# A change to a kernel

A Trainium2 kernel in Tile for eight cores. Each change is traced through the code before it is run; then its result is given, and at the end why.

## The inputs

From the reference program:

~~~python
D_MODEL = 1024
BATCH = 1
SEQ = 512
DEPTH = 1
ATTN_HEADS = 8
ATTN_HEAD_DIM = 64
ATTN_QK = ATTN_HEADS * 2 * ATTN_HEAD_DIM
ATTN_V = ATTN_HEADS * 2 * ATTN_HEAD_DIM
Q_BLOCK = 128
REL_BUCKETS = 32
REL_MAX_DIST = 128
SSM_EXPAND = 2
SSM_INNER = SSM_EXPAND * D_MODEL
SSM_HEAD_DIM = 64
SSM_HEADS = SSM_INNER // SSM_HEAD_DIM
SSM_GROUPS = 8
SSM_HEADS_PER_GROUP = SSM_HEADS // SSM_GROUPS
SSM_STATE = 128
SSM_CONV = 4
SSM_CHUNK = 128
SSM_CONV_DIM = SSM_INNER + 2 * SSM_GROUPS * SSM_STATE
FFN_DIM = ((8 * D_MODEL // 3 + 127) // 128) * 128
FFN_CONV = 3
N_BRANCHES = 2
IN_PROJ_SIZES = (ATTN_QK, ATTN_QK, ATTN_V, SSM_INNER, SSM_CONV_DIM, 2 * SSM_HEADS, N_BRANCHES * D_MODEL)
IN_PROJ_DIM = 2 * ATTN_QK + ATTN_V + SSM_INNER + SSM_CONV_DIM + 2 * SSM_HEADS + N_BRANCHES * D_MODEL
RMS_EPS = 1e-6
kernel_name = "hybrid_diffattn_bissd_convglu"
~~~

The reference program's inputs, by name, type and shape, before any split over the cores:

~~~text
x: bfloat16 [1, 512, 1024]
norm1_w: bfloat16 [1, 1024]
w_in: bfloat16 [1, 1024, 11328]
q_norm_w: bfloat16 [1, 64]
k_norm_w: bfloat16 [1, 64]
rel_bias: bfloat16 [32, 8]
lambda_q1: bfloat16 [1, 64]
lambda_k1: bfloat16 [1, 64]
lambda_q2: bfloat16 [1, 64]
lambda_k2: bfloat16 [1, 64]
subln_w: bfloat16 [1, 128]
w_attn_out: bfloat16 [1, 1024, 1024]
ssm_conv_w: bfloat16 [1, 4, 4096]
ssm_conv_b: bfloat16 [1, 4096]
dt_bias_f: bfloat16 [1, 32]
a_log_f: bfloat16 [1, 32]
dt_bias_b: bfloat16 [1, 32]
a_log_b: bfloat16 [1, 32]
d_skip: bfloat16 [1, 32]
ssm_norm_w: bfloat16 [1, 2048]
w_ssm_out: bfloat16 [1, 2048, 1024]
w_out: bfloat16 [1, 1024, 1024]
norm2_w: bfloat16 [1, 1024]
w_ffn_up: bfloat16 [1, 1024, 5632]
ffn_conv_w: bfloat16 [1, 3, 5632]
ffn_conv_b: bfloat16 [1, 5632]
w_ffn_down: bfloat16 [1, 2816, 1024]
~~~

## The kernel

This version passes the check below. Parts that the changes do not touch are left out, as marked.

~~~python
import re
from contextlib import ExitStack
import numpy as np
import ml_dtypes
import concourse.bass as bass
from concourse import mybir
from concourse.replica_groups import get_cc_xor_peer_info
AX = ("core_a", "core_b", "hbm")
FP = mybir.dt.float32
BF = mybir.dt.bfloat16
HF = mybir.dt.float16
ACT = mybir.ActivationFunctionType
ALU = mybir.AluOpType
EPS = 1e-6
LAMBDA_INIT = 0.8 - 0.6 * 1.0
GROUP = [list(range(8))]
GATE_V = 2
PAIRS = [(0, 0), (0, 1), (1, 0), (0, 2), (1, 1), (2, 0)]
BIAS = {
    "dsk": -152.0,
    "warm_y": -986.7,
    "norm10": 41.0,
    "norm11": 49.3,
    "norm12": 237.3,
    "norm13": 205.4,
    "bias0": -194.4,
    "vectors0": 481.2,
    "qk0": 196.5,
    "qk1": 117.7,
    "vdt0": 22.9,
    "attention0": 162.4,
    "attend0": -82.1,
    "gates0": -154.5,
    "skip_lambda0": -143.8,
    "warm0": -159.7,
    "late_vectors0": 34.8,
    "conv1": 3.6,
    "zproj0": 6.7,
    "ssd0": -35.9,
    "phase0": 77.1,
    "late_weights0": -49.2,
    "conv0": 23.4,
    "phase1": -22.8,
    "bias_read0": 34.3,
    "weights30": -238.0,
    "conv3": 207.0,
    "conv2": -63.1,
    "ffn0": 27.5,
    "down0": -79.4,
    "outproj0": -381.1,
    "cb_b0": -18.3,
    "ffn_consts0": -277.5,
    "zproj1": 27.2,
    "weights20": 117.1,
    "states0": -7.3,
    "ynorm0": 106.0,
    "": 99.9,
    "decays0": 210.2,
    "phase3": -58.6,
    "phase2": 53.4,
}
def input_shard_spec():
    return {
        "rel_bias": (None, AX),
        "dt_bias_f": (None, AX),
        "dt_bias_b": (None, AX),
        "a_log_f": (None, AX),
        "a_log_b": (None, AX),
        "d_skip": (None, AX),
        "ssm_norm_w": (None, AX),
    }
def _bucket_onehot():
    d = np.arange(1024) - 511
    n = np.abs(d)
    b = np.minimum(n, 8)
    for t in (12, 16, 23, 32, 46, 64, 91):
        b = b + (n >= t)
    b = b + np.where(d > 0, 16, 0)
    return (np.arange(32)[:, None] == b[None, :]).astype(ml_dtypes.bfloat16)
def _constants():
    i = np.arange(128)
    r, c = i[:, None], i[None, :]
    mats = [r == c, r > c, r < c, r <= c, r >= c, np.ones((128, 128)), (r // 64) == (c // 64)]
    return np.concatenate([np.asarray(m, dtype=np.float32) for m in mats], axis=1).astype(ml_dtypes.bfloat16)
class _Ref:
    def __init__(self, vt, chain, idx):
        self.vt, self.chain, self.idx = vt, chain, idx
    def __getitem__(self, key):
        k = key if isinstance(key, tuple) else (key,)
        p = k[0] if isinstance(k[0], slice) else slice(None)
        lo = 0 if p.start is None else p.start
        hi = self.vt.shape[0] if p.stop is None else p.stop
        q = slice(lo // 32, -(-hi // 32)) if (lo, hi) != (0, self.vt.shape[0]) else slice(None)
        return _Ref(self.vt, self.chain + [("get", k)], self.idx[(q,) + k[1:]])
    def rearrange(self, pattern, **sizes):
        left, right = (s.strip() for s in pattern.split("->"))
        toks = lambda s: [g.strip("()").split() for g in re.findall(r"\([^)]*\)|\S+", s)]
        shape, names = [], []
        for g, n in zip(toks(left), self.idx.shape):
            known = 1
            for a in g:
                known *= sizes.get(a, 1)
            for a in g:
                shape.append(sizes[a] if a in sizes and len(g) > 1 else n // known if len(g) > 1 else n)
                names.append(a)
        r = toks(right)
        idx = self.idx.reshape(shape).transpose([names.index(a) for g in r for a in g])
        out, i = [], 0
        for g in r:
            n = 1
            for _ in g:
                n *= idx.shape[i]
                i += 1
            out.append(n)
        return _Ref(self.vt, self.chain + [("rearrange", pattern, sizes)], idx.reshape(out))
    def unsqueeze(self, d):
        return _Ref(self.vt, self.chain + [("unsqueeze", d)], np.expand_dims(self.idx, d))
    def to_broadcast(self, shape):
        return _Ref(self.vt, self.chain + [("to_broadcast", shape)], self.idx)
    def real(self):
        ap = self.vt.tile
        for c in self.chain:
            if c[0] == "get":
                ap = ap[c[1] if len(c[1]) > 1 else c[1][0]]
            elif c[0] == "rearrange":
                ap = ap.rearrange(c[1], **c[2])
            else:
                ap = getattr(ap, c[0])(c[1])
        return ap
class _Tile(_Ref):
    def __init__(self, shape, dtype, name, tag, make, slots):
        n = max(1, shape[0] // 32)
        idx = np.arange(n * int(np.prod(shape[1:]))).reshape([n] + list(shape[1:]))
        super().__init__(self, [], idx)
        self.shape, self.dtype, self.name, self.tag, self.make, self.slots = shape, dtype, name, tag, make, slots
        self.size, self.tile, self.slot, self.uses, self.left = idx.size, None, None, [], 0
class _Op:
    def __init__(self, eng, fn, args, kw, cost, outs, ins, order=None):
        self.eng, self.calls, self.cost, self.outs, self.ins = eng, [(fn, args, kw)], cost, outs, ins
        self.deps, self.users, self.done, self.bias, self.order = {}, [], None, 0.0, order
        self.lat, self.asyn, self.hold, self.xfer, self.psums, self.kind = 0.2, False, False, None, [], None
        self.lane, self.alts, self.cols, self.load = None, None, 0, 0.0
class _Program:
    LAT = {"PE": 0.21, "ACT": 0.19, "DVE": 0.12, "POOL": 0.15, "SP": 0.0}
    def __init__(self):
        self.ops, self.access, self.tags, self.key, self.wait_pid = [], {}, {}, "", 0.0
    def record(self, op):
        same = self.ops[-1] if self.ops else None
        vt = op.outs[0].vt if op.outs else None
        if (
            op.eng == "PE" and same is not None and same.eng == "PE" and same.outs[0].vt is vt
            and not getattr(same, "closed", False)
        ):
            same.calls += op.calls
            same.cost += op.cost
            same.cols += op.cols
            same.load += op.load
            target = same
        else:
            op.i = len(self.ops)
            op.key = self.key
            self.ops.append(op)
            target = op
        for ref, w in [(r, True) for r in op.outs] + [(r, False) for r in op.ins]:
            t = ref.vt
            mask = np.zeros(t.size, bool)
            mask[ref.idx.ravel()] = True
            acc = self.access.setdefault(id(t), [])
            if not acc:
                self.first_touch(t, target)
            for o, ow, om in acc:
                if o is not target and (w or ow) and not (w and ow and o.asyn and op.asyn) and (om & mask).any():
                    target.deps[o] = True
            if w and not op.asyn:
                acc[:] = [a for a in acc if a[0] is target or (a[2] & ~mask).any()]
            acc.append((target, w, mask))
            if target not in t.uses:
                t.uses.append(target)
        return target
    def first_touch(self, t, op):
        lst = self.tags.setdefault(t.tag, [])
        lst.append(t)
        t.prev = lst[-1 - t.slots] if t.slots > 0 and len(lst) > t.slots else None
    def link(self):
        ops = self.ops
        for lst in self.tags.values():
            for t in lst:
                if t.prev is not None:
                    for u in t.uses:
                        for o in t.prev.uses:
                            if o is not u and o not in u.deps and o.i < u.i:
                                u.deps[o] = True
        phase, members, load = [], [], None
        for o in ops:
            if o.kind == "load":
                for m in members:
                    o.deps.setdefault(m, False)
                if load is not None:
                    o.deps.setdefault(load, False)
                load, members = o, []
            elif o.kind is not None:
                members.append(o)
                o.deps.setdefault(load, False)
        last = {}
        for o in ops:
            if o.order is not None:
                if o.order in last:
                    o.deps.setdefault(last[o.order], False)
                last[o.order] = o
        for o in ops:
            for d in o.deps:
                d.users.append(o)
    def run(self, t0, bias):
        ops = self.ops
        for o in reversed(ops):
            o.prio = o.cost + o.lat + max((u.prio for u in o.users), default=0.0)
        for o in ops:
            o.prio += bias.get(o.key, 0.0)
            o.wait = len(o.deps)
        psum = [t for t in self.tags.get("ps", [])]
# ... lines 221 to 229 left out
        while ready:
            best = {}
            ests = []
            for o in ready:
                est = free[o.eng]
                for d, data in o.deps.items():
                    est = max(est, d.vis if data and (d.eng != o.eng or d.asyn) else d.end + d.raw)
                if o.lane is not None and len(lanes[o.lane]) >= 8:
                    est = max(est, lanes[o.lane][-8])
                need = [r.vt for r in o.outs if r.vt.tag == "ps" and r.vt.slot is None]
                if need:
                    s = min(range(8), key=lambda k: slot_free[k])
                    if slot_free[s] == float("inf"):
                        continue
                    est = max(est, slot_free[s])
                if o.alts is not None:
                    cand = []
                    for e, fn, cost in o.alts:
# ... lines 248 to 255 left out
                b = best.get(o.eng)
                if b is None or est < b:
                    best[o.eng] = est
            assert ests, "no psum bank can be given to a ready instruction"
# ... lines 260 to 267 left out
            for r in o.outs:
                t = r.vt
                if t.tag == "ps" and t.slot is None:
                    t.slot = max(
                        (k for k in range(8) if slot_free[k] <= est), key=lambda k: slot_free[k]
                    )
                    slot_free[t.slot] = float("inf")
            if o.asyn:
                o.end = est + o.issue
                if o.xfer is not None:
                    begin = max(dma_free, o.end + o.pre)
                    dma_free = begin + o.xfer
                    o.vis = dma_free + o.post
                else:
                    o.vis = o.end + o.post
                if o.lane is not None:
                    lanes[o.lane].append(o.vis)
                if o.hold:
# ... lines 286 to 302 left out
    TICK = 8192 / 2400.0
# ... lines 304 to 316 left out
    def emit(self, order):
        for o in order:
            for fn, args, kw in o.calls:
                for r in list(args) + list(kw.values()):
                    if isinstance(r, _Ref) and r.vt.tile is None:
                        r.vt.tile = r.vt.make(r.vt)
                fix = lambda r: r.real() if isinstance(r, _Ref) else r
                fn(*[fix(a) for a in args], **{k: fix(v) for k, v in kw.items()})
class _Engine:
    def __init__(self, prog, name, eng):
        self._p, self._n, self._e = prog, name, eng
# ... lines 328 to 374 left out
    def _cost(self, fname, outs, ins, kw):
# ... lines 376 to 378 left out
        if self._n == "ACT":
            extra = sum(isinstance(kw.get(k), _Ref) for k in ("scale", "accum_out"))
            if "accum_out" in kw or isinstance(kw.get("bias"), _Ref):
                extra += 1.0
            return 1.3 if fname.startswith("preload") else n / 1400 + 0.112 + 0.093 * extra
# ... lines 384 to 399 left out
    def __init__(self, engines):
        self._engines = engines
    def __getattr__(self, fname):
        def call(*args, **kw):
            (first, name), rest = self._engines[0], self._engines[1:]
            op = getattr(first, name.get(fname, fname))(*args, **kw)
            op.alts = [(op.eng, op.calls[0][0], op.cost)]
            for e, name in rest:
                f = name.get(fname, fname)
                outs, ins = op.outs, op.ins
                op.alts.append((e._n, getattr(e._e, f), e._cost(f, outs, ins, kw)))
            return op
        return call
def kernel(tc, ins, outs):
# ... lines 414 to 418 left out
    toep_d = nc.dram_tensor("toep_scratch", [128 * 1025], BF)
    w_in = ins["w_in"][0]
    prog = _Program()
    V, A, G, T, SY = (
        _Engine(prog, n, e)
        for n, e in (("DVE", nc.vector), ("ACT", nc.scalar), ("POOL", nc.gpsimd), ("PE", nc.tensor), ("SP", nc.sync))
    )
    VG = _Either([(V, {}), (G, {})])
    AV = _Either([(A, {"copy": "copy"}), (V, {"copy": "tensor_copy"})])
    with ExitStack() as es:
        P = es.enter_context(tc.sbuf_pool(name="sb", bufs=1))
        PS = es.enter_context(tc.psum_pool(name="ps", bufs=1))
        E = mybir.EngineType
        def make_ps(t):
            return PS.tile(t.shape, t.dtype, name=t.name, tag=f"ps{t.slot}")
        def make_sb(t):
            return P.tile(t.shape, t.dtype, name=t.name, tag=t.tag)
        def make_wk(t):
            k = prog.tags[t.tag].index(t)
            return P.tile(t.shape, t.dtype, name=t.name, tag=f"{t.tag}_{k % t.slots}")
        def psum(name="ps", dtype=FP, shape=None):
            return _Tile(shape or [128, 512], dtype, name, "ps", make_ps, 0)
        def sb(shape, dtype, name, tag=None):
            return _Tile(shape, dtype, name, tag or name, make_sb, 1)
        def wtmp(shape, dtype, name, bufs=2):
            return _Tile(shape, dtype, name, "wk_" + name, make_wk, bufs)
        w1b = sb([128, 1024], BF, "w1b")
# ... lines 446 to 508 left out
        def wtile(name, n):
            return sb([128, 8, n], BF, name)
        def wcols(dst, off, n):
            prog.run_bytes = 2 * n
            SY.dma_start(
                out=dst, in_=w_in[:, bass.ds(off, n)].rearrange("(k p) n -> p k n", p=128)
            )
# ... lines 516 to 522 left out
        def weights2():
            yield 0
            wcols(wBC[:, :, 0:128], pid * 128 + 7168, 128)
            wcols(wBC[:, :, 128:256], pid * 128 + 8192, 128)
            wcols(wx[:], pid * 256 + 5120, 256)
# ... lines 528 to 542 left out
        def late_vectors():
            yield 21.0
            yield 30.0
            G.dma_start(out=vB[0:8, 0:128], in_=ins["norm2_w"][0].rearrange("(j c) -> j c", j=8))
            G.dma_start(
                out=vB[8:14, 0:352],
                in_=ins["ffn_conv_w"][0].rearrange("k (s c) -> k s c", s=2)[:, :, bass.ds(pid * 352, 352)],
            )
            G.dma_start(
                out=vB[14:16, 0:352],
                in_=ins["ffn_conv_b"][0].rearrange("(s c) -> s c", s=2)[:, bass.ds(pid * 352, 352)],
            )
        X = {}
# ... lines 556 to 561 left out
        def wd0(i, tag):
            Wd0.append(sb([128, 2, 1024], BF, f"Wd0{i}", tag))
            SY.dma_start(out=Wd0[i][:], in_=wdv[0:128, 2 * i : 2 * i + 2, :])
# ... lines 565 to 586 left out
        def tvec(src, name, cols=1):
            t = sb([128, cols, 32], FP, name)
            pt = psum("pv", BF, [128, cols, 128])
            for c in range(cols):
                T.transpose(pt[:, c, :], src[:, c * 128 : c * 128 + 128], ident)
            V.tensor_copy(t[:], pt[:, :, 0:32])
            return t
        def exchange(fn, dst, src):
            op = _Op("POOL", fn, (dst, src), {}, 0.0, [dst], [src], "exchange")
            op.asyn, op.hold, op.issue, op.pre, op.post = True, True, 0.1, 0.4, 0.35
            op.xfer = dst.idx.size // dst.idx.shape[0] * dst.vt.shape[0] * 2 / 360e3
            op.cost = op.xfer + 1.0
            prog.record(op)
        def a2a_now(dst, src):
            with tc.collective(replica_groups=GROUP, shared_outs=[dst], sems=1) as cc:
                inc = cc.remote_dma_broadcast_einops(dst, src, remote_sem=cc.sems[0], rearrange="R p S f -> S p R f")
                cc.wait_inc(cc.sems[0], inc, acquire=[dst])
        def a2a(dst, src):
            exchange(a2a_now, dst, src)
        def agn_now(*pairs):
            with tc.collective(
                replica_groups=GROUP, shared_outs=list(pairs[: len(pairs) // 2]), sems=len(pairs) // 2
            ) as cc:
                ds, xs = pairs[: len(pairs) // 2], pairs[len(pairs) // 2 :]
                incs = [
                    cc.remote_dma_broadcast_einops(d, x, remote_sem=cc.sems[i], repeat="R p f -> S p R f")
                    for i, (d, x) in enumerate(zip(ds, xs))
                ]
                for i, d in enumerate(ds):
                    cc.wait_inc(cc.sems[i], incs[i], acquire=[d])
        def agn(*pairs):
            ds, xs = [d for d, _ in pairs], [x for _, x in pairs]
            op = _Op("POOL", agn_now, (*ds, *xs), {}, 0.0, ds, xs, "exchange")
            op.asyn, op.hold, op.issue, op.pre, op.post = True, True, 0.1, 0.4, 0.35
            op.xfer = sum(d.idx.size // d.idx.shape[0] * d.vt.shape[0] for d in ds) * 2 / 360e3
            op.cost = op.xfer + 1.0
            prog.record(op)
# ... lines 624 to 627 left out
        def norm1(r):
            t = 12.0 + 0.95 * r
            yield 4 - r
            junk = wtmp([128, 1024], BF, name="junk", bufs=1)
            xn = wtmp([128, 1024], HF, name="xn", bufs=3)
            if r < 3:
                A.activation(junk[:], x_sb[:, r, :], ACT.Square, accum_out=ss[:, r : r + 1])
                V.tensor_tensor(out=xn[:], in0=x_sb[:, r, :], in1=w1b[:], op=ALU.mult)
            else:
                V.tensor_tensor_reduce(
                    out=junk[:], in0=x_sb[:, r, :], in1=x_sb[:, r, :], scale=1.0, scalar=0.0,
                    op0=ALU.mult, op1=ALU.add, accum_out=ss[:, r : r + 1],
                )
                V.tensor_tensor(out=xn[:], in0=x_sb[:, r, :], in1=w1b[:], op=ALU.mult)
            A.activation(rst[:, r : r + 1], ss[:, r : r + 1], ACT.Ln, scale=1.0 / 1024, bias=epsc[:, 0:1])
            A.activation(rst[:, r : r + 1], rst[:, r : r + 1], ACT.Exp, scale=-0.5)
            yield t + 1.0
            dr = wtmp([128, 128], HF, name="dr")
            V.tensor_scalar(out=dr[:], in0=ident, scalar1=rst[:, r : r + 1], scalar2=None, op0=ALU.mult)
            pts = []
            for hf in range(2):
                pt = psum("pt", FP, [128, 4, 128])
                for k in range(4):
                    kk = hf * 4 + k
                    T.matmul(pt[:, k, :], xn[:, kk * 128 : kk * 128 + 128], dr[:], start=True, stop=True)
                pts.append(pt)
            yield t + 1.5
            AV.copy(hT[:, 0:4, r * 128 : r * 128 + 128], pts[0][:])
            AV.copy(hT[:, 4:8, r * 128 : r * 128 + 128], pts[1][:])
        def warm():
            yield 0
            p = psum("warm")
            for i in range(10):
                T.matmul(p[:], one512[:, 0:128], one512[:], start=True, stop=True)
        def projT(w, a, n=128, split=8):
            p = psum("pp")
            for k in range(8):
                if k % split == 0 and k:
                    prog.ops[-1].closed = True
                T.matmul(p[0:n, :], w[:, k, a : a + n], hT[:, k, :], start=(k == 0), stop=(k == 7))
            return p
        def bias():
            yield 16.6
            tabb = sb([32, 128], BF, "tabb")
# ... lines 672 to 681 left out
        def bias_read():
            yield 23.0
            td = toep_d[:]
            X["Bw"] = Bw = sb([128, 896], BF, "Bw")
            SY.dma_start(out=Bw[:], in_=td[0 : 128 * 1024].rearrange("(p m) -> p m", m=1024)[:, 127:1023], reads=[toep_v])
# ... lines 687 to 694 left out
        def vectors():
# ... lines 696 to 704 left out
            for i, nm in enumerate(("B", "C", "x0", "x1")):
                yield 22.0 + i * 1.5
                for col in conv_cols[nm]:
                    VG.tensor_scalar(
                        out=dgA[:, col, :], in0=ident, scalar1=vAT[:, col : col + 1], scalar2=1.0,
                        op0=ALU.mult, op1=ALU.mult,
                    )
        def skip_lambda():
            yield 28.5
            for j in range(2):
                V.tensor_copy(dskf[0:64, j : j + 1], dsk[0:64, 2 * j : 2 * j + 1])
                V.tensor_copy(dskf[64:128, j : j + 1], dsk[64:128, 2 * j + 1 : 2 * j + 2])
                VG.tensor_scalar(
                    out=dgD[:, j, :], in0=ident, scalar1=dskf[:, j : j + 1], scalar2=1.0, op0=ALU.mult, op1=ALU.mult
                )
# ... lines 720 to 726 left out
            V.scalar_tensor_tensor(
                out=nlam[:], in0=ls[:, 1:2], scalar=-LAMBDA_INIT, in1=ls[:, 0:1], op0=ALU.add, op1=ALU.subtract
            )
        def qk(i):
            yield 18.5 + 2.1 * i
            p = projT((wq, wk)[i], 0)
            yield 20.7 + 2.1 * i
            sq = wtmp([128, 512], BF, name="sq")
            A.activation(sq[:], p[:], ACT.Square)
            yield 22.9 + 0.6 * i
            p2 = psum("pn")
            T.matmul(p2[:], blk, sq[:], start=True, stop=True)
            rs = wtmp([128, 512], FP, name="rs")
            A.activation(rs[:], p2[:], ACT.Ln, scale=1.0 / 64, bias=epsc[:, 0:1])
            A.activation(rs[:], rs[:], ACT.Exp, scale=-0.5)
            X[f"qk{i}"] = t = sb([128, 512], HF, f"qk{i}")
            V.scalar_tensor_tensor(
                out=t[:], in0=p[:], scalar=(wqk[:, 0:1] if i == 0 else 1.0), in1=rs[:], op0=ALU.mult, op1=ALU.mult
            )
        v_sb = sb([128, 4, 128], BF, "v_sb")
        dt = sb([128, 4, 8], FP, "dt")
        da = sb([128, 4, 8], BF, "da")
        def vdt():
            dtr = sb([128, 4, 8], FP, "dtr")
            for r in range(4):
# ... lines 752 to 757 left out
                yield 23.6 + 0.6 * r
                V.tensor_tensor(out=dtr[:, r, :], in0=p[:, 128:136], in1=dtb[:], op=ALU.add)
                AV.copy(v_sb[:, r, :], p[:, 0:128])
            yield 26.0
            dab = sb([128, 4, 8], FP, "dab")
            A.activation(dab[:], dtr[:], ACT.Abs)
            A.activation(dab[:], dab[:], ACT.Exp, scale=-1.0)
            A.activation(dab[:], dab[:], ACT.Ln, bias=epsc[:, 2:3])
            V.scalar_tensor_tensor(out=dt[:], in0=dtr[:], scalar=0.0, in1=dab[:], op0=ALU.max, op1=ALU.add)
            aexp = sb([128, 8], FP, "aexp")
            A.activation(aexp[:], alg[:], ACT.Exp)
# ... lines 769 to 771 left out
            )
        def silu_from(p, name, bias, n=128, tag=None):
            t = sb([128, 512], BF, name, tag)
            A.activation(t[0:n], p[0:n, :], ACT.Silu, bias=bias)
            return t
        def conv(i):
# ... lines 778 to 783 left out
            yield t + 2.2
            pad = pads[nm]
            AV.copy(pad[:, 2:514], p[:])
            yield t + 4.2
            pc = psum("pc")
            for k in range(4):
                T.matmul(pc[:], dgA[:, conv_cols[nm][k], :], pad[:, k : k + 512], start=(k == 0), stop=(k == 3))
            yield t + 5.5
            X[nm] = silu_from(pc, f"cv_{nm}", X["vAT"][:, bo : bo + 1])
        def phase(name):
            yield 0
            A.preload_act_table_set(name)
        def zproj(j):
            t = 38.6 + 2.1 * j
            yield t
            p = projT(wz, 128 * j, split=2)
            yield t + 2.2
            X[f"z{j}"] = zt = sb([128, 512], BF, f"zs{j}")
            A.activation(zt[:], p[:], ACT.Silu)
        snd_g = sb([128, 8, 2, 64], BF, "snd_g")
        rcv_g = sb([128, 8, 2, 64], BF, "rcv_g")
        def gates():
            yield 0
            for j in range(2):
                p = projT(wg, 128 * j, split=2)
                A.activation(
                    snd_g[:, :, j, :], p[:].rearrange("p (s c) -> p s c", s=8), ACT.Tanh, scale=0.5
                )
            a2a(rcv_g[:].rearrange("p r j c -> p r (j c)"), snd_g[:].rearrange("p r j c -> p r (j c)"))
        snd_o = sb([128, 8, 64], BF, "snd_o")
        rcv_o = sb([128, 8, 64], BF, "rcv_o")
        def attention():
# ... lines 816 to 823 left out
            for i in range(4):
# ... lines 825 to 836 left out
                for m in range(2):
                    lg = wtmp([128, 512], FP, name="lg", bufs=3)
                    V.tensor_tensor_reduce(
                        out=lg[:], in0=pp[m][:], in1=Bw[:, 384 - 128 * i : 896 - 128 * i], scale=1.0,
                        scalar=-3.0e38, op0=ALU.add, op1=ALU.max, accum_out=mx[:, i, m : m + 1],
                    )
                    V.tensor_scalar(
                        out=nmx[:, i, m : m + 1], in0=mx[:, i, m : m + 1], scalar1=-1.0, scalar2=None, op0=ALU.mult
                    )
                    lgs.append(lg)
                yield t + 1.6
                for m in range(2):
                    A.activation(
                        Pm[m][:, i, :], lgs[m][:], ACT.Exp, bias=nmx[:, i, m : m + 1], accum_out=sums[:, i, m : m + 1]
                    )
                yield t + 3.2
# ... lines 853 to 859 left out
        def attend():
            Pm, dgn = X["Pm"], X["dgn"]
            AT = sb([128, 4, 512], BF, "AT")
# ... lines 863 to 876 left out
            yield 48.0
            sqo = wtmp([128, 512], BF, name="sq")
            A.activation(sqo[:], pO[:], ACT.Square)
            pn = psum("pn")
            T.matmul(pn[:], ones, sqo[:], start=True, stop=True)
            rs = wtmp([128, 512], FP, name="rs")
            A.activation(rs[:], pn[:], ACT.Ln, scale=1.0 / 128, bias=epsc[:, 0:1])
            A.activation(rs[:], rs[:], ACT.Exp, scale=-0.5)
            V.scalar_tensor_tensor(
                out=snd_o[:].rearrange("p s c -> p (s c)"), in0=pO[:], scalar=wsub[:, 0:1], in1=rs[:],
                op0=ALU.mult, op1=ALU.mult,
            )
# ... lines 889 to 896 left out
        def decays():
# ... lines 898 to 913 left out
            for c in range(4):
                yield 31.0 + 2.0 * c
                pD = psum("pD")
                for d, (lh, m) in enumerate(((Us, Vf), (Ub, Vb))):
                    vd = wtmp([128, 4, 128], BF, name=f"vd{d}")
                    VG.tensor_tensor(
                        out=vd[:], in0=m.unsqueeze(1).to_broadcast([128, 4, 128]),
                        in1=da[:, c, d * 4 : d * 4 + 4].unsqueeze(2).to_broadcast([128, 4, 128]), op=ALU.mult,
# ... lines 922 to 925 left out
        S = [sb([128, 4, 256], BF, f"S{d}") for d in range(2)]
# ... lines 927 to 929 left out
        def cb_b():
            yield 34.2
            pcb = psum("pcb", FP, [128, 4, 128])
            BT, CT = X["B"], X["C"]
# ... lines 934 to 946 left out
        def ssd():
# ... lines 948 to 963 left out
            def scaled(eng, dst, w, c):
                eng.tensor_tensor(
                    out=dst, in0=xs[:, c, :].rearrange("p (h q) -> p h q", h=4),
                    in1=w.unsqueeze(2).to_broadcast([128, 4, 64]), op=ALU.mult,
                )
            yield 41.5
            for k in range(6):
                for d in range(2):
                    c, w = PAIRS[k]
                    src = (wf[:, d, (c, 3 - c)[d], :], w2[:, d, (c, 1 - c)[d], :] if c < 2 else None, w3[:, d, :])[w]
                    scaled(VG, xw[d][:, k], src, (c, 3 - c)[d])
            for c in range(4):
                yield 42.0 + 1.4 * c
                for d in range(2):
                    scaled(VG, xdt[d][:, c], dt[:, c, d * 4 : d * 4 + 4], c)
                for d in range(2):
                    M = wtmp([128, 4, 128], BF, name=f"M{d}")
                    VG.tensor_tensor(
                        out=M[:], in0=Ds[c][:], in1=cbm[d][:, c, :].unsqueeze(1).to_broadcast([128, 4, 128]),
                        op=ALU.mult,
# ... lines 984 to 990 left out
        def states():
            for n, d in ((1, 0), (1, 1), (2, 0), (2, 1), (3, 0), (3, 1)):
                yield 0
                c = n if d == 0 else 3 - n
                ps_ = psum("pstt", FP, [128, 256])
                mine = [k for k in range(6) if PAIRS[k][0] + PAIRS[k][1] + 1 == n]
                for k in mine:
                    s = (PAIRS[k][0], 3 - PAIRS[k][0])[d]
                    T.matmul(
                        ps_[:], X["Bs"][:, s, :], xw[d][:, k].rearrange("p h q -> p (h q)"),
                        start=(k == mine[0]), stop=(k == mine[-1]),
                    )
                AV.copy(S[d][:, c, :], ps_[:])
                pi = psum("pi", FP, [128, 256])
                T.matmul(pi[:], X["C"][:, c * 128 : c * 128 + 128], S[d][:, c, :], start=True, stop=True)
                yi = wtmp([128, 256], BF, name=f"yi{d}")
                V.tensor_tensor(
                    out=yi[:].rearrange("p (h q) -> p h q", h=4), in0=pi[:].rearrange("p (h q) -> p h q", h=4),
                    in1=(gf if d == 0 else gb)[:, c, :].unsqueeze(2).to_broadcast([128, 4, 64]), op=ALU.mult,
                )
                for j in range(2):
                    T.matmul(
                        X["pY"][j][:, c * 128 : c * 128 + 128], yi[:, j * 128 : j * 128 + 128], ident,
                        start=False, stop=(n == 3), skip_group_check=True,
                    )
        snd_y = sb([128, 8, 2, 64], BF, "snd_y")
        rcv_y = sb([128, 8, 2, 64], BF, "rcv_y")
        def ynorm():
            yield 0
            pY = X["pY"]
            yz = [sb([128, 512], FP, f"yz{j}") for j in range(2)]
            sqy = [wtmp([128, 512], BF, "sq") for j in range(2)]
            rs = wtmp([128, 512], FP, "rs")
            for c0, c1 in ((1, 3), (0, 1), (3, 4)):
                cs = slice(c0 * 128, c1 * 128)
                pn = psum("pn")
                for j in range(2):
                    V.tensor_tensor(out=yz[j][:, cs], in0=X[f"z{j}"][:, cs], in1=pY[j][:, cs], op=ALU.mult)
                    A.activation(sqy[j][:, cs], yz[j][:, cs], ACT.Square)
                    T.matmul(pn[:, cs], ones, sqy[j][:, cs], start=(j == 0), stop=(j == 1))
                A.activation(rs[:, cs], pn[:, cs], ACT.Ln, scale=1.0 / 256, bias=epsc[:, 0:1])
                A.activation(rs[:, cs], rs[:, cs], ACT.Exp, scale=-0.5)
                for j in range(2):
                    V.scalar_tensor_tensor(
                        out=snd_y[:, 2 * c0 : 2 * c1, j, :],
                        in0=yz[j][:, cs].rearrange("p (s c) -> p s c", c=64), scalar=wsn[:, j : j + 1],
                        in1=rs[:, cs].rearrange("p (s c) -> p s c", c=64), op0=ALU.mult, op1=ALU.mult,
                    )
            a2a(rcv_y[:].rearrange("p r j c -> p r (j c)"), snd_y[:].rearrange("p r j c -> p r (j c)"))
        def ffn_consts():
            yield 49.0
            X["vBT"] = vBT = tvec(vB, "vBT", 3)
            X["dgF"] = dgF = sb([128, 9, 128], BF, "dgF", "oneh")
            for j in range(GATE_V, 3):
                yield 56.0 + j
                for k in range(3):
                    VG.tensor_scalar(
                        out=dgF[:, k * 3 + j, :], in0=ident, scalar1=vBT[:, j, 8 + 2 * k : 9 + 2 * k], scalar2=1.0,
                        op0=ALU.mult, op1=ALU.mult,
                    )
        def outproj():
            yield 53.0
            ma = sb([128, 8, 64], FP, "ma", "S0")
            ms = sb([128, 8, 64], FP, "ms", "S1")
            mix = sb([128, 8, 64], BF, "mix", "qk0")
            for hf in range(2):
                pa = psum("pa", FP, [128, 4, 64])
                hs = slice(hf * 4, hf * 4 + 4)
                for q in range(4):
                    m = hf * 4 + q
                    for r in range(8):
                        T.matmul(
                            pa[:, q, :], Wa[:, r, m * 128 : m * 128 + 128], rcv_o[:, r, :],
                            start=(r == 0), stop=(r == 7),
                        )
                V.scalar_tensor_tensor(
                    out=ma[:, hs], in0=rcv_g[:, hs, 0, :], scalar=1.0, in1=pa[:], op0=ALU.add, op1=ALU.mult
                )
            key0, prog.key = prog.key, "warm_y"
            pw = psum("warm")
            for i in range(10):
                prog.ops[-1].closed = True
                T.matmul(pw[:], one512[:, 0:128], one512[:], start=True, stop=True, reads=[snd_y[:]])
            prog.key = key0
            for hf in range(2):
                psd = psum("psd", FP, [128, 4, 64])
                hs = slice(hf * 4, hf * 4 + 4)
                for q in range(4):
                    m = hf * 4 + q
                    for r in range(8):
                        for j in range(2):
                            T.matmul(
                                psd[:, q, :], Ws[r // 4][:, r % 4 * 2 + j, m * 128 : m * 128 + 128],
                                rcv_y[:, r, j, :], start=(r == 0 and j == 0), stop=(r == 7 and j == 1),
                            )
                V.scalar_tensor_tensor(
                    out=ms[:, hs], in0=rcv_g[:, hs, 1, :], scalar=1.0, in1=psd[:], op0=ALU.add, op1=ALU.mult
                )
                V.tensor_tensor(out=mix[:, hs], in0=ma[:, hs], in1=ms[:, hs], op=ALU.add)
            gate_t = sb([1, 2], BF, "gate_t")
            for src in (rcv_y[0:1, 0, 0, 0:2], rcv_g[0:1, 0, 0, 0:2]):
                SY.dma_start(out=gate_t[0:1, 0:2], in_=src)
            wd0(2, "AT")
            wd0(3, "wg")
            Wd1 = sb([128, 8, 1024], BF, "Wd1", "Ws0")
            Wd2 = sb([128, 8, 1024], BF, "Wd2", "Ws1")
            SY.dma_start(out=Wd1[:, 0:2, :], in_=wdv[128:256, 0:2, :])
            yield 70.0
            vBT = X["vBT"]
            X["rcv_h"] = rcv_h = sb([128, 2, 8, 4, 64], BF, "rcv_h", "hT")
            snd_h = sb([128, 2, 4, 64], BF, "snd_h", "Bs")
            sq2 = sb([128, 8, 64], BF, "sq2", "v_sb")
            X["x2b"] = x2b = sb([128, 8, 64], BF, "x2b", "qk1")
            pxs = []
            for hf in range(2):
                px = psum("px", FP, [128, 4, 64])
                for q in range(4):
                    m = hf * 4 + q
                    T.matmul(px[:, q, :], xown[:, m * 128 : m * 128 + 128], ident[:, 0:64], start=True, stop=False)
                    for k in range(8):
                        T.matmul(
                            px[:, q, :], Wo[k][:, m * 128 : m * 128 + 128], mix[:, k, :], start=False, stop=(k == 7)
                        )
                V.tensor_tensor(
                    out=snd_h[:, hf], in0=px[:],
                    in1=vBT[:, 0, hf * 4 : hf * 4 + 4].unsqueeze(2).to_broadcast([128, 4, 64]), op=ALU.mult,
                )
                A.activation(sq2[:, hf * 4 : hf * 4 + 4, :], px[:], ACT.Square)
                pxs.append(px)
            pn = psum("pn", FP, [128, 64])
            for m in range(8):
                T.matmul(pn[:], ones, sq2[:, m, :], start=(m == 0), stop=(m == 7))
            rs2 = sb([128, 64], FP, "rs2")
            X["rsa"] = rsa = sb([128, 8, 64], FP, "rsa", "xs")
            A.activation(rs2[:], pn[:], ACT.Ln, scale=1.0 / 1024, bias=epsc[:, 0:1])
            A.activation(rs2[:], rs2[:], ACT.Exp, scale=-0.5)
            agn(
                *((rcv_h[:, hf].rearrange("p r k c -> p r (k c)"), snd_h[:, hf].rearrange("p k c -> p (k c)"))
                  for hf in range(2)),
                (rsa[:], rs2[:]),
            )
            gate_f = sb([1, 2], FP, "gate_f")
            SY.dma_start(out=gate_f[0:1, 0:2], in_=rs2[0:1, 0:2])
            for r in range(2, 8, 2):
                SY.dma_start(out=Wd1[:, r : r + 2, :], in_=wdv[128:256, r : r + 2, :])
            for r in range(0, 8, 2):
                SY.dma_start(out=Wd2[0:96, r : r + 2, :], in_=wdv[256:352, r : r + 2, :])
            X["Wd"] = [
                [Wd0[r // 2][:, r % 2, :] for r in range(8)],
                [Wd1[:, r, :] for r in range(8)],
                [Wd2[0:96, r, :] for r in range(8)],
            ]
            for hf in range(2):
                AV.copy(x2b[:, hf * 4 : hf * 4 + 4, :], pxs[hf][:])
            A.preload_act_table_set("silu_and_others")
        def ffn():
            yield 0
            rcv_h, Wup, dgF, vBT = X["rcv_h"], X["Wup"], X["dgF"], X["vBT"]
            tiles = [(j, s, 128 if j < 2 else 96) for j in range(3) for s in range(2)]
            pu, pads_, X["act"] = {}, {}, []
            for kh in range(2):
                for j, s, n in tiles:
                    if kh == 0:
                        pu[j, s] = psum("pu")
                    a = 352 * s + 128 * j
                    for k in range(4):
                        T.matmul(
                            pu[j, s][0:n, :].rearrange("p (r c) -> p r c", r=8), Wup[:, kh * 4 + k, a : a + n],
                            rcv_h[:, kh, :, k, :], start=(kh == 0 and k == 0), stop=(kh == 1 and k == 3),
                            skip_group_check=True,
                        )
            for j, s, n in tiles:
                pad = sb([128, 514], BF, f"padf{j}{s}", (("xdt0", "xdt1"), ("xw0", "xw1"), ("yz0", "yz1"))[j][s])
                V.memset(pad[:, 0:1], 0.0)
                V.memset(pad[:, 513:514], 0.0)
                pads_[j, s] = pad
            for j in range(3):
                n = 128 if j < 2 else 96
                for s in range(2):
                    V.tensor_tensor(
                        out=pads_[j, s][0:n, 1:513], in0=pu[j, s][0:n, :],
                        in1=X["rsa"][0:n].rearrange("p r c -> p (r c)"), op=ALU.mult,
                    )
                def taps(s, bias):
                    tap = [vBT[0:n, j, 8 + s + 2 * k : 9 + s + 2 * k] for k in range(3)]
                    pad = pads_[j, s]
                    v0 = wtmp([128, 512], FP, "lg", 3)
                    if bias is None:
                        A.activation(v0[0:n], pad[0:n, 0:512], ACT.Copy, scale=tap[0])
                    else:
                        A.activation(v0[0:n], pad[0:n, 0:512], ACT.Identity, scale=tap[0], bias=bias)
                    v1 = wtmp([128, 512], FP, "rs")
                    V.scalar_tensor_tensor(
                        out=v1[0:n], in0=pad[0:n, 1:513], scalar=tap[1], in1=v0[0:n], op0=ALU.mult, op1=ALU.add
                    )
                    v2 = wtmp([128, 512], BF, "sq") if s else wtmp([128, 512], FP, "xn", 3)
                    V.scalar_tensor_tensor(
                        out=v2[0:n], in0=pad[0:n, 2:514], scalar=tap[2], in1=v1[0:n], op0=ALU.mult, op1=ALU.add
                    )
                    return v2
                if j < GATE_V:
                    pc = taps(0, None)
                else:
                    pc = psum("pcf")
                    for k in range(3):
                        T.matmul(
                            pc[0:n, :], dgF[0:n, k * 3 + j, 0:n], pads_[j, 0][0:n, k : k + 512],
                            start=(k == 0), stop=(k == 2),
                        )
                val3 = taps(1, vBT[0:n, j, 15:16])
                sg = silu_from(pc, f"sg{j}", vBT[0:n, j, 14:15], n, ("cv_x0", "cv_x1", "cv_B")[j])
                act = sb([128, 8, 64], BF, f"act{j}", ("snd_y", "snd_g", "dgn")[j])
                V.tensor_tensor(
                    out=act[0:n].rearrange("p r c -> p (r c)"), in0=sg[0:n], in1=val3[0:n], op=ALU.mult
                )
                rcv_a = sb([128, 8, 64], BF, f"rcv_a{j}", ("cv_C", "zs0", "zs1")[j])
                a2a(rcv_a[0:n], act[0:n])
                X["act"].append(rcv_a)
        def down():
            yield 0
            pd = [psum(f"pd{h}", FP, [128, 4, 64]) for h in range(2)]
            for h in range(2):
                T.matmul(
                    pd[h][:].rearrange("p m c -> p (m c)"), ident,
                    X["x2b"][:, h * 4 : h * 4 + 4, :].rearrange("p m c -> p (m c)"),
                    start=True, stop=False, skip_group_check=True,
                )
            for j in range(3):
                n = 128 if j < 2 else 96
                for h in range(2):
                    for m in range(4):
                        a = (h * 4 + m) * 128
                        for r in range(8):
                            T.matmul(
                                pd[h][:, m, :], X["Wd"][j][r][:, a : a + 128], X["act"][j][0:n, r, :],
                                start=False, stop=(j == 2 and r == 7), skip_group_check=True,
                            )
            X["fin"] = []
            for h in range(2):
                fT = sb([128, 4, 64], BF, f"fT{h}", ("snd_o", "rcv_o")[h])
                AV.copy(fT[:], pd[h][:])
                pf = psum("pf", BF, [128, 4, 128])
                for q in range(4):
                    T.transpose(pf[0:64, q, :], fT[:, q, :], ident)
                fin = sb([64, 512], BF, f"fin{h}", ("snd_g", "rcv_g")[h])
                AV.copy(fin[:], pf[0:64].rearrange("p q c -> p (q c)"))
                X["fin"].append(fin)
        def gather_rows():
            fin = [f.tile for f in X["fin"]]
            ov = out[0].rearrange("(r p) n -> p r n", p=64)
            rcv = [P.tile([64, 8, 512], BF, name=f"rcv_f{h}", tag=("hT", "x_sb")[h]) for h in range(2)]
            cols = [slice(h * 512, h * 512 + 512) for h in range(2)]
            route = lambda core, r, node: get_cc_xor_peer_info(core, r, node_id_4=node)
            with tc.collective(replica_groups=GROUP, shared_outs=[r[:] for r in rcv], sems=2) as cc:
                for arm in tc.SwitchCoreId([E.Pool, E.SP, E.Activation]):
                    rank = arm.logical % 8
                    if rank:
                        to = route(arm.logical, rank, arm.node_id_4)
                        for h in range(2):
                            cc.remote_dma(
                                rcv[h][:, rank, :], fin[h][:], remote_sem=cc.sems[h],
                                pid=to.peer_pid, routing_id=to.peer_routing_id, dma_engine_mask=to.peer_dma_mask,
                            )
                        continue
                    masks = [route(arm.logical + r, r, arm.node_id_4).peer_dma_mask for r in range(1, 8)]
                    cc.wait_entry_barrier(synchronizes=[rcv[0][:], rcv[1][:]])
                    for h in range(2):
                        cc.wait_inc(cc.sems[h], sum(bin(m).count("1") for m in masks), acquire=[rcv[h][:]])
                    for h in range(2):
                        eng = nc.sync if h else nc.scalar
                        eng.dma_start(out=ov[:, 0, cols[h]], in_=fin[h][:])
                        eng.dma_start(out=ov[:, 1:8, cols[h]], in_=rcv[h][:, 1:8, :])
        chains = [warm(), late_vectors(), bias(), weights2(), bias_read(), weights3()] + [norm1(r) for r in range(4)]
        chains += [vectors(), qk(0), qk(1), vdt(), skip_lambda(), decays()]
        chains += [attention(), phase("silu_and_others")]
        chains += [conv(i) for i in range(4)]
        chains += [zproj(0), zproj(1), phase("natural_log_exp_and_others")]
        chains += [cb_b(), ssd(), states(), attend(), ffn_consts()]
        chains += [late_weights(), ynorm(), phase("silu_and_others"), gates(), phase("natural_log_exp_and_others"), outproj(), ffn(), down()]
        seen = {}
        for chain in chains:
            name = chain.__name__
            k = seen[name] = seen.get(name, -1) + 1
            prog.key = name + str(k)
            if name == "norm1":
                next(chain)
            for _ in chain:
                pass
        prog.link()
        order = prog.run(8.7, BIAS)
        with nc.allow_low_precision(reason="gates are sent in bf16"), tc.manual_schedule(
            engines={E.PE, E.Activation, E.DVE, E.Pool, E.SP}
        ):
            prog.emit(order)
        gather_rows()
~~~

## The check

Each version is built for the chip and then run in the instruction-level simulator with its race detector on. The run must end, and the outputs must be finite and agree with the reference within bounds. A version can fail by a data race, a semaphore race, a deadlock, NaN or inf, wrong values, a read of memory that it has not written, or a refusal by the build. The simulator fills memory that was never written with NaN and refuses most reads of bytes that still belong to an earlier tile. Tile gives a tile its slot at its first write; tiles of one tag take their slots in the order in which the code first writes them, while other ready work may be reordered; a deadlock over slots is found when the kernel is built. The race detector takes semaphore waits and drains, with what follows from them, as order. Queue order serves between TensorE's matmuls and transposes, except in the row-tile case below; on another engine it does not order a compute instruction's write after an earlier compute instruction's read, whatever the distance. It also counts as data races, when nothing orders them, two engines on one PSUM bank and 32-partition quadrant, reads included; two matmuls from different row tiles of one tiling mode into one bank and quadrant; and two Pool instructions in which different Q7 cores both read or both write the same 16 partitions, the cores being counted from each operand's start partition. A wait on an engine's compute instruction covers its earlier compute instructions. Most reads of SBUF or PSUM bytes last written under another tensor's name are refused, padding included.

## Change 1, to the kernel above

~~~diff
--- before.py
+++ after.py
@@ -14,7 +14,7 @@
 EPS = 1e-6
 LAMBDA_INIT = 0.8 - 0.6 * 1.0
 GROUP = [list(range(8))]
-GATE_V = 2
+GATE_V = 1
 PAIRS = [(0, 0), (0, 1), (1, 0), (0, 2), (1, 1), (2, 0)]
 BIAS = {
     "dsk": -152.0,
@@ -1180,11 +1180,11 @@
                     else:
                         A.activation(v0[0:n], pad[0:n, 0:512], ACT.Identity, scale=tap[0], bias=bias)
                     v1 = wtmp([128, 512], FP, "rs")
-                    V.scalar_tensor_tensor(
+                    VG.scalar_tensor_tensor(
                         out=v1[0:n], in0=pad[0:n, 1:513], scalar=tap[1], in1=v0[0:n], op0=ALU.mult, op1=ALU.add
                     )
                     v2 = wtmp([128, 512], BF, "sq") if s else wtmp([128, 512], FP, "xn", 3)
-                    V.scalar_tensor_tensor(
+                    VG.scalar_tensor_tensor(
                         out=v2[0:n], in0=pad[0:n, 2:514], scalar=tap[2], in1=v1[0:n], op0=ALU.mult, op1=ALU.add
                     )
                     return v2
~~~

### Trace

1. Hunks, in order.
 - `GATE_V = 1`: in `ffn_consts` the loop `range(GATE_V, 3)` becomes j = 1, 2 and writes slices k*3+1 of `dgF` (tag "oneh"). In `ffn`, j = 1 moves from `taps(0, None)` to the `pcf` matmul branch, with one more PSUM tile and fewer "lg", "rs" and "xn" temporaries.
 - The `v1` operation goes from `V` to `VG`: it reads `pad`, `tap[1]` and `v0`, and writes tag wk_rs.
 - The `v2` operation goes from `V` to `VG`: it reads `pad`, `tap[2]` and `v1`, and writes wk_sq or wk_xn.

2. Are the diagonals that j = 1 reads all written? `ffn_consts` writes j=1: slices 1, 4, 7; j=2: slices 2, 5, 8. `ffn` reads `dgF[0:n, k * 3 + j, 0:n]`: for j=1, n=128, slices 1, 4, 7; for j=2, n=96, slices 2, 5, 8. Slices 0, 3, 6 are neither written nor read. The shape [128, 9, 128] already holds index 7, so the tile does not grow.

3. Are the scalars behind the new diagonals defined? They are `vBT[:, 1, 8 + 2k]`, from columns 128..255 of `vB`. `late_vectors` fills `vB[8:14, 0:352]`, so rows 8, 10, 12 (s = 0) exist for all 128 channels. Row 8+2k is the tap that `taps(0, ...)` took as 8 + s + 2k with s = 0, so tap k keeps its meaning.

4. Does the matmul see a complete pad? For k=0 it reads columns 0..511, k=1 reads 1..512, k=2 reads 2..513. Columns 0 and 513 come from the memsets, and 1..512 from the `tensor_tensor` with `rsa`. `pads_[1, 0]` has n = 128, so every partition read is written. Output is 512 fp32, one bank, `start` at k=0 and `stop` at k=2. The Trainium skill states that the first matmul must clear the written bits; this one does. Writing a tap to bf16 loses nothing, since `ffn_conv_w` is bf16 already; the same holds for j = 2.

5. Can PSUM run out? Six `pu` tiles take six of eight banks, and two `pd` tiles may take the others. The `pcf` for j=1 depends on `pads_[1, 0]`, whose writer reads `pu[1, 0]`. By then that bank's last reader is placed, and the `pu` release needs only `rsa`, never `pcf`. A bank therefore becomes free. Silu reads `pc[0:n, :]` on ACT, after the PE group through the recorded dependency.

6. Do the rotating tags still line up? `make_wk` picks the slot by index in first-touch order, and `link` makes each user wait on the earlier user of that slot. With j=1, s=0 gone, each list is shorter by one; the "xn" tile of 512 fp32 is 2048 bytes, equal to 1024 fp16. Nothing in the program counts on a fixed parity.

7. Are the operands legal for the Pool engine's memory? `pad` is SBUF bf16, `v0` and `v1` SBUF fp32, `tap` an SBUF fp32 column, and `v2` SBUF. No PSUM operand occurs: `pu` is consumed by `V.tensor_tensor` and `pcf` by ACT. This matters because GpSimd cannot reach PSUM, as the skill's PSUM page states.

8. Does Pool order break? If both operations land on Pool, `v2` reads what `v1` wrote, each from partition 0, n = 128 or 96. The skill's GPSIMD page warns that a later Pool instruction may read stale data of a different core; here core k reads partitions that core k wrote. Tile tracks `v1` as a dependency besides.

9. Can Pool work deadlock with the exchanges held there? An `a2a` for j follows its `act`, which needs that j's `v2`. The emitted order respects dependencies, so no `v2` is queued behind the exchange that waits for it. All eight cores emit the same order.

10. Is `scalar_tensor_tensor` itself accepted on Pool? The kernel elsewhere gives `VG` only `tensor_scalar` and `tensor_tensor`. `_Either` fetches `getattr(e._e, f)` on the Pool engine, so the method must exist and take a column scalar. The Trainium skill does not say whether GpSimd has this form; it lists the instruction only among vector ones. `_cost`, `run` and `__getattr__` are partly left out, so how often Pool is picked is unseen. The suspicion stays open as a risk, with no printed line showing a refusal.

11. Weighing: data, banks, slots and order hold. The riskiest new access is the Pool read of `v1` by `v2`, closed by the equal start partitions and the recorded dependency. The remaining doubt is a build refusal of the Pool form. A pass is expected.

Verdict before the run: it passes the check (chance of passing: 64 in 100).

### Result

The version was refused by the build.

~~~text
ValueError: I-1410: Engine Pool is invalid for TensorScalarPtr instruction. Must be DVE. A scalar_tensor_tensor runs only on the Vector engine (DVE), and the compiler refuses the program. Use nc.vector.scalar_tensor_tensor
~~~

## Trying a fix

Step 10 already named this fault as its open risk. I-1410 refuses "Engine Pool" for `TensorScalarPtr`, the form that `VG.scalar_tensor_tensor` offers to Pool for `v1` and `v2`. Both lines are the fault and return to `V`; `GATE_V = 1` is not, and stays.

~~~diff
--- before.py
+++ after.py
@@ -1181,9 +1181,9 @@
                         A.activation(v0[0:n], pad[0:n, 0:512], ACT.Identity, scale=tap[0], bias=bias)
                     v1 = wtmp([128, 512], FP, "rs")
-                    VG.scalar_tensor_tensor(
+                    V.scalar_tensor_tensor(
                         out=v1[0:n], in0=pad[0:n, 1:513], scalar=tap[1], in1=v0[0:n], op0=ALU.mult, op1=ALU.add
                     )
                     v2 = wtmp([128, 512], BF, "sq") if s else wtmp([128, 512], FP, "xn", 3)
-                    VG.scalar_tensor_tensor(
+                    V.scalar_tensor_tensor(
                         out=v2[0:n], in0=pad[0:n, 2:514], scalar=tap[2], in1=v1[0:n], op0=ALU.mult, op1=ALU.add
                     )
~~~

Every printed `scalar_tensor_tensor` is then bound to `V`, so the refused form cannot reach Pool. What remains is the matmul branch for j = 1: diagonals 1, 4 and 7 are written, no SBUF tile is added, and its `pcf` bank can come from a `pu` tile already read. The refusal may have hidden a fault in the new emission order over banks and rotating tags, but recorded dependencies cover the rotating tags and `run` gives out a bank only as `slot_free` allows, so a pass is likely. Chance of passing: 89 in 100.

The patched version passed the check.

The run confirms that the refusal is gone and that `GATE_V = 1` passes with it; the patched version was not run on a chip. The patch cures the fault by keeping both operations on the engine that takes them. It gives up the part of the change that let `v1` and `v2` go to Pool, which was the fault itself. No other printed `scalar_tensor_tensor` uses `VG`, so nothing else needs mending.

## Why change 1 failed

The rule comes from the message: a `scalar_tensor_tensor` runs only on the Vector engine, wherever its operands lie. Before the change, `V` bound both operations in `taps` to that engine. `VG` adds Pool through `op.alts.append(...)`, and eight operations became candidates: two for s = 1 in each of three trips of j, and two for s = 0 at j = 0. Which one was given to Pool is not shown.

On a chip. The build refuses this version, so no program exists and nothing reaches a chip.

The trace in hindsight. Step 10 reached the right place and then let it go. It asked whether the instruction is accepted on Pool, and closed with "no printed line showing a refusal". Absence of a refusal was taken as room for a pass.

The printed code gave a hint: every other `scalar_tensor_tensor` shown, in `skip_lambda`, `qk`, `vdt`, `attend`, `ynorm` and `outproj`, is on `V`, while similar work in `tensor_scalar` and `tensor_tensor` form goes to `VG`. That is a warning, not a proof.

Step 7 tested only the memory of the operands, which is one part of legality on an engine; the instruction itself is another. Steps 8 and 9 reasoned about order for an instruction that Pool cannot take. Step 11 then called the Pool read of `v1` the riskiest point and expected a pass, although the doubt it set second, a build refusal, was the one that decided.

Steps 2 to 5 decide whether the matmul branch for j = 1 is sound, and they hold. The refused build could not test them; the patched version keeps `GATE_V = 1` and passes.

To carry over. When an edit moves a call to another engine or to an either-engine wrapper, check that the target engine accepts that very instruction, apart from whether it can reach the operands. A form the kernel uses on one engine only is a reason to make that check, not a proof of a refusal.
